# A change to a kernel

A Trainium2 kernel in Tile. Each change is traced through the code before it is run; then its result is given, and at the end why.

## The inputs

From the reference program:

~~~python
D_MODEL = 1024
BATCH = 1
SEQ = 512
DEPTH = 2
DEC_BATCH = 1
DEC_SEQ = 256
PAST_LEN = 128
GRID_W = 64
CHUNK = 128
A_WIDTH = D_MODEL // 2
A_GROUPS = 4
A_GROUP_DIM = A_WIDTH // A_GROUPS
NA_HEADS = 8
NA_HEAD_DIM = (D_MODEL - A_WIDTH) // NA_HEADS
NA_WIDTH = NA_HEADS * NA_HEAD_DIM
NA_KH_MAX = 8
NA_KW = 16
DIFF_HEADS = 8
DIFF_HEAD_DIM = D_MODEL // DIFF_HEADS // 2
DIFF_WIDTH = DIFF_HEADS * 2 * DIFF_HEAD_DIM
D_FF = 4 * D_MODEL
Q_BLOCK = 128
LN_EPS = 1e-5
DEEPNORM_ALPHA = (2 * DEPTH) ** 0.25
DEEPNORM_BETA = (8 * DEPTH) ** -0.25
kernel_name = "hybrid_gmlp_natten_diffattn_encoder"
_first_inputs = setup_inputs
_narrow_inputs = setup_inputs
~~~

The reference program's inputs, by name, type and shape:

~~~text
x_prompt: float32 [1, 512, 1024]
x_sample: float32 [1, 256, 1024]
l0_w_in: float32 [1024, 2560]
l0_w_out: float32 [1024, 1024]
l0_gate_ln_g: float32 [512]
l0_gate_ln_b: float32 [512]
l0_w_spatial: float32 [4, 128, 128]
l0_b_spatial: float32 [4, 128]
l0_na_rpb: float32 [8, 15, 31]
l0_ln1_g: float32 [1024]
l0_ln1_b: float32 [1024]
l0_w_ff1: float32 [1024, 4096]
l0_w_ff2: float32 [4096, 1024]
l0_ln2_g: float32 [1024]
l0_ln2_b: float32 [1024]
l1_w_in: float32 [1024, 3072]
l1_w_out: float32 [1024, 1024]
l1_lambda_q1: float32 [64]
l1_lambda_k1: float32 [64]
l1_lambda_q2: float32 [64]
l1_lambda_k2: float32 [64]
l1_subln_g: float32 [128]
l1_ln1_g: float32 [1024]
l1_ln1_b: float32 [1024]
l1_w_ff1: float32 [1024, 4096]
l1_w_ff2: float32 [4096, 1024]
l1_ln2_g: float32 [1024]
l1_ln2_b: float32 [1024]
~~~

## The kernel

This version passes the check below. Lines that stand in the diff are not repeated here, as marked.

~~~python
import math
from contextlib import ExitStack
import numpy as np
import concourse.bass as bass
import concourse.tile as tile
from concourse import mybir
from concourse.masks import make_identity
F32 = mybir.dt.float32
F32R = mybir.dt.float32r
AF = mybir.ActivationFunctionType
ALU = mybir.AluOpType
P = 128
D = 1024
NK = 8
NP, NS = 512, 256
NT = NP + NS
TT = NT // P
HALF = NT // 2
NHEAD = 8
DH = 64
GRID_W = 64
KW = 16
RPB_R, RPB_C = 15, 31
PADC = 48
DFF = 4096
EPS = 1e-5
# ... lines 27 to 32 stand in the diff
        nc = self.nc
# ... lines 34 to 41 stand in the diff
        self.ident = keep.tile([P, P], F32, name="ident")
# ... lines 43 to 56 stand in the diff
    def mm3(self, ps, lh, ll, rh, rl, start, stop):
        mm = self.nc.tensor.matmul
        mm(ps, lh, rh, start=start, stop=False)
        mm(ps, lh, rl, start=False, stop=False)
        mm(ps, ll, rh, start=False, stop=stop)
# ... lines 62 to 68 stand in the diff
        hi = pool.tile([P, D], F32R, tag="w", name=self.uid("wh"))
# ... lines 70 to 83 stand in the diff
        return t
    def col(self, vec, name):
        t = self.keep.tile([P, 1], F32, name=name)
        self.nc.sync.dma_start(t, bass.AP(tensor=vec.tensor, offset=vec.offset, ap=[[1, P], [1, 1]]))
        return t
    def norm(self, x, n, g, b):
        nc = self.nc
        c = n // 512
        st = self.stat(12)
        for i in range(c):
# ... lines 94 to 130 stand in the diff
        mn, sm, r = self.stat(), self.stat(), self.stat()
        nc.vector.tensor_tensor_reduce(out=p, in0=ps, in1=bneg, scale=1.0, scalar=3e38,
                                       op0=ALU.add, op1=ALU.min, accum_out=mn)
        nc.scalar.activation(p, p, AF.Exp, bias=mn, scale=-1.0, accum_out=sm)
        nc.vector.reciprocal(r, sm)
        return p, r
# ... lines 137 to 232 stand in the diff
                self.mm3(vps[t], self.xh[hf][:, k, cs], self.xl[hf][:, k, cs], wh, wl, k == 0, k == NK - 1)
        gg = self.row(pl, a["gate_g"], 512)
        gb = self.row(pl, a["gate_b"], 512)
# ... lines 236 to 300 stand in the diff
        nc.gpsimd.memset(mask, 0.0)
        for i in range(2):
            rows = slice(i * 64, i * 64 + 64)
            nc.gpsimd.affine_select(out=mask[rows, :48], in_=mask[rows, :48], pattern=[[1, 48]],
                                    compare_op=ALU.is_ge, fill=BIG, base=KW // 2, channel_multiplier=-1)
            nc.gpsimd.affine_select(out=mask[rows, 16:], in_=mask[rows, 16:], pattern=[[-1, 48]],
                                    compare_op=ALU.is_ge, fill=BIG, base=KW // 2 - 1 - 16, channel_multiplier=1)
        n = NHEAD * RPB_R
        sm = pl.tile([P, D], F32, tag="raw", name="rpbs")[:, :P]
        nc.vector.memset(sm, 0.0)
        nc.sync.dma_start(sm[:n, PADC:PADC + RPB_C], a["rpb"])
        nc.vector.tensor_scalar(sm, sm, -1.0, None, op0=ALU.mult)
        dp = self.ctx.enter_context(self.tc.tile_pool(name="scr", bufs=1, space=bass.MemoryType.DRAM))
        scratch = dp.tile([n, GRID_W, P], F32, name="rpbpad")
        nc.sync.dma_start(scratch, sm[:n, None, :].to_broadcast([n, GRID_W, P]))
        return mask, scratch
# ... lines 317 to 394 stand in the diff
        W = 896
        al = pl.tile([P, W], F32, tag="tb", name=self.uid("al"))
# ... lines 397 to 443 stand in the diff
        for i in (1, 2):
            x = self.row(pl, a[f"lq{i}"], DH)
            y = self.row(pl, a[f"lk{i}"], DH)
            nc.vector.tensor_mul(x, x, y)
            s, e = self.stat(), self.stat()
            nc.vector.reduce_sum(s, x, axis=mybir.AxisListType.X)
            nc.scalar.activation(e, s, AF.Exp)
            es.append(e)
        lam = self.keep.tile([P, 1], F32, name="lam")
# ... lines 453 to 465 stand in the diff
        k, n = w.shape
        return c(w.reshape(NK, P, n // P, P).transpose(2, 1, 0, 3).reshape(n // P, P, NK * P))
    def vtiles(w):
        n = w.shape[1]
        return c(w.reshape(2, 4, P, n // 256, 256).transpose(3, 0, 2, 1, 4).reshape(n // 256, 2, P, 1024))
    def ktiles(w):
        return c(w.reshape(w.shape[0] // P, P, w.shape[1]))
    i = {k: np.asarray(v) for k, v in i.items()}
    x = np.concatenate([i["x_prompt"][0], i["x_sample"][0]], axis=0)
    w0, w1 = i["l0_w_in"], i["l1_w_in"]
    r = {
        "xt": c(x.T.reshape(NK, P, NT)),
        "x": c(x),
        "wv0": c(w0[:, 512:1024].reshape(4, 2, P, 512).transpose(0, 2, 1, 3).reshape(4, P, 1024)),
        "wf0": ftiles(np.concatenate([w0[:, :512], w0[:, 1024:2048]], axis=1)),
        "wva0": vtiles(w0[:, 2048:]),
        "wo0": ktiles(i["l0_w_out"]),
        "gate_g": i["l0_gate_ln_g"], "gate_b": i["l0_gate_ln_b"],
        "wsp": c(i["l0_w_spatial"].transpose(2, 0, 1).reshape(P, 512)),
        "bsp": c(i["l0_b_spatial"].reshape(512)),
        "rpb": c(i["l0_na_rpb"].reshape(NHEAD * RPB_R, RPB_C)),
        "wf1": ftiles(w1[:, :2048]),
        "wva1": vtiles(w1[:, 2048:]),
        "wo1": ktiles(i["l1_w_out"]),
        "subln_g": i["l1_subln_g"],
    }
    for n in (1, 2):
        r[f"lq{n}"], r[f"lk{n}"] = i[f"l1_lambda_q{n}"], i[f"l1_lambda_k{n}"]
    for l in range(2):
        r[f"ff1_{l}"] = ftiles(i[f"l{l}_w_ff1"])
        r[f"ff2_{l}"] = ktiles(i[f"l{l}_w_ff2"])
        for n in (1, 2):
            r[f"ln{n}{l}_g"], r[f"ln{n}{l}_b"] = i[f"l{l}_ln{n}_g"], i[f"l{l}_ln{n}_b"]
    return {k: c(v) for k, v in r.items()}
def kernel(**inputs):
    import concourse.bacc as bacc
    from concourse.bass_utils import run_bass_kernel_spmd
    nc = bacc.Bacc("TRN2", target_bir_lowering=False, num_devices=1, dynamic_dma_scratch_size=1024)
    arrays, args = {}, {}
    for name, v in host_layout(inputs).items():
        arrays[f"in_{name}_dram"] = v
        args[name] = nc.dram_tensor(f"in_{name}_dram", v.shape, mybir.dt.from_np(v.dtype), kind="ExternalInput").ap()
    outs = [nc.dram_tensor(f"out_{i}_dram", (n, D), F32, kind="ExternalOutput").ap() for i, n in enumerate((NP, NS))]
    with tile.TileContext(nc) as tc:
        trunk(tc, args, outs)
    r = run_bass_kernel_spmd(nc, [arrays], core_ids=[0])
    return r.results[0]["out_0_dram"].reshape(1, NP, D), r.results[0]["out_1_dram"].reshape(1, NS, D)
~~~

## The check

Each version is built for the chip and then run in the instruction-level simulator with its race detector on. The run must end, and the outputs must be finite and agree with the reference within bounds. A version can fail by a data race, a semaphore race, a deadlock, NaN or inf, wrong values, a read of memory that it has not written, or a refusal by the build. The simulator fills memory that was never written with NaN and refuses most reads of bytes that still belong to an earlier tile. Tile gives a tile its slot at its first write; tiles of one tag take their slots in the order in which the code first writes them, while other ready work may be reordered; a deadlock over slots is found when the kernel is built. The race detector takes semaphore waits and drains, with what follows from them, as order. Queue order serves between TensorE's matmuls and transposes, except in the row-tile case below; on another engine it does not order a compute instruction's write after an earlier compute instruction's read, whatever the distance. It also counts as data races, when nothing orders them, two engines on one PSUM bank and 32-partition quadrant, reads included; two matmuls from different row tiles of one tiling mode into one bank and quadrant; and two Pool instructions in which different Q7 cores both read or both write the same 16 partitions, the cores being counted from each operand's start partition. A wait on an engine's compute instruction covers its earlier compute instructions. Most reads of SBUF or PSUM bytes last written under another tensor's name are refused, padding included.

## Change 1, to the kernel above

~~~diff
--- before.py
+++ after.py
@@ -27,6 +27,24 @@
 ALPHA = 4.0 ** 0.25
 LAM_INIT = 0.8 - 0.6 * math.exp(-0.3)
 BIG = 1e30
+def flat(*lists):
+    return [q for l in lists for q in l]
+def weave(main, fill):
+    total_m, total_f = sum(c for c, _ in main), sum(c for c, _ in fill)
+    done, i = 0.0, 0
+    used = 0.0
+    for c, fn in main:
+        fn()
+        done += c
+        while i < len(fill) and used * total_m < done * total_f:
+            used += fill[i][0]
+            fill[i][1]()
+            i += 1
+    for _, fn in fill[i:]:
+        fn()
+def run(jobs):
+    for _, fn in jobs:
+        fn()
 class Trunk:
     def __init__(self, ctx, tc, a, outs):
         self.ctx, self.tc, self.nc, self.a, self.outs = ctx, tc, tc.nc, a, outs
@@ -34,8 +52,8 @@
         keep = ctx.enter_context(tc.tile_pool(name="keep", bufs=1))
         self.keep = keep
         self.psum = ctx.enter_context(
-            tc.tile_pool(name="psum", bufs=8, space=bass.MemoryType.PSUM))
-        self.small = ctx.enter_context(tc.tile_pool(name="small", bufs=12))
+            tc.tile_pool(name="psum", bufs=1, space=bass.MemoryType.PSUM))
+        self.small = ctx.enter_context(tc.tile_pool(name="small", bufs=1))
         self.xh = [keep.tile([P, NK, HALF], F32R, name=f"xh{h}") for h in range(2)]
         self.xl = [keep.tile([P, NK, HALF], F32R, name=f"xl{h}") for h in range(2)]
         self.nat = [keep.tile([P, D], F32, name=f"nat{t}") for t in range(TT)]
@@ -43,14 +61,18 @@
         make_identity(nc, self.ident)
         self.eps = keep.tile([P, 1], F32, name="eps")
         nc.vector.memset(self.eps, EPS)
+        self.half = keep.tile([P, 1], F32, name="half")
+        nc.vector.memset(self.half, -0.5)
         self.n = 0
+        self.ph = ""
+        self.turns = []
     def uid(self, s):
         self.n += 1
-        return f"{s}_{self.n}"
-    def bank(self):
-        return self.psum.tile([P, 512], F32, tag="ps", name=self.uid("ps"))
+        return f"{s}{self.ph}_{self.n}"
+    def bank(self, tag="ps"):
+        return self.psum.tile([P, 512], F32, tag=tag, name=self.uid(tag), bufs={"ps": 3, "pa": 5}[tag])
     def stat(self, w=1):
-        return self.small.tile([P, w], F32, tag=f"st{w}", name=self.uid("st"), bufs=16 if w == 1 else 4)
+        return self.small.tile([P, w], F32, tag=f"st{w}", name=self.uid("st"), bufs={1: 20, 2: 4, 12: 4}[w])
     def tok(self, t):
         h, o = divmod(t, 3)
         return h, slice(o * P, (o + 1) * P)
@@ -62,7 +84,7 @@
     def split(self, src, hi, lo):
         self.nc.scalar.copy(hi, src)
         self.nc.vector.tensor_sub(lo, src, hi.bitcast(F32))
-    def weights(self, pool, src, shape=None):
+    def weights(self, pool, src):
         nc = self.nc
         raw = pool.tile([P, D], F32, tag="raw", name=self.uid("raw"))
         nc.sync.dma_start(raw, src)
@@ -70,14 +92,19 @@
         lo = pool.tile([P, D], F32R, tag="w", name=self.uid("wl"))
         self.split(raw, hi, lo)
         return hi, lo
-    def ftile(self, ws, k):
-        return [w[:, k * P:(k + 1) * P] for w in ws]
-    def proj_half(self, ws, hf):
-        ps = self.bank()[:, :HALF]
-        for k in range(NK):
-            wh, wl = self.ftile(ws, k)
-            self.mm3(ps, wh, wl, self.xh[hf][:, k, :], self.xl[hf][:, k, :], k == 0, k == NK - 1)
-        return ps
+    def proj_half(self, ws, hf, evac, step=1):
+        box = {}
+        def q(k0):
+            def f():
+                if k0 == 0:
+                    box["ps"] = self.bank()[:, :HALF]
+                for k in range(k0, k0 + step):
+                    wh, wl = [w[:, k * P:(k + 1) * P] for w in ws()]
+                    self.mm3(box["ps"], wh, wl, self.xh[hf][:, k, :], self.xl[hf][:, k, :], k == 0, k == NK - 1)
+                if k0 + step == NK:
+                    evac(box["ps"])
+            return f
+        return [(489 * step, q(k)) for k in range(0, NK, step)]
     def row(self, pool, vec, n=D, tag="raw"):
         t = pool.tile([P, n], F32, tag=tag, name=self.uid("row"))
         self.nc.sync.dma_start(t, bass.AP(tensor=vec.tensor, offset=vec.offset, ap=[[0, P], [1, n]]))
@@ -94,37 +121,71 @@
             nc.vector.bn_stats(st[:, 6 * i:6 * i + 6], x[:, i * 512:(i + 1) * 512])
         mv = self.stat(2)
         nc.vector.bn_aggr(mv, st[:, :6 * c].rearrange("p (c s) -> p c s", s=6))
-        lg, rs = self.stat(), self.stat()
-        nc.scalar.activation(lg, mv[:, 1:2], AF.Ln, bias=self.eps, scale=1.0)
-        nc.scalar.activation(rs, lg, AF.Exp, scale=-0.5)
+        ve, rs = self.stat(), self.stat()
+        nc.vector.tensor_scalar(ve, mv[:, 1:2], EPS, None, op0=ALU.add)
+        nc.gpsimd.tensor_tensor(rs, ve, self.half, op=ALU.pow)
         nc.vector.scalar_tensor_tensor(x, x, mv[:, 0:1], g, op0=ALU.subtract, op1=ALU.mult)
         nc.vector.scalar_tensor_tensor(x, x, rs, b, op0=ALU.mult, op1=ALU.add)
     def turn(self, t):
         nc = self.nc
         hf, cs = self.tok(t)
-        for q in range(2):
-            ps = self.bank()
-            for j in range(4):
-                k = 4 * q + j
-                nc.tensor.transpose(ps[:, j * P:(j + 1) * P], self.nat[t][:, k * P:(k + 1) * P], self.ident)
-            self.split(ps.rearrange("p (k c) -> p k c", c=P),
-                       self.xh[hf][:, 4 * q:4 * q + 4, cs], self.xl[hf][:, 4 * q:4 * q + 4, cs])
-    def nat_slice(self, ws, act, first, finish=None):
-        nc = self.nc
+        def q(i):
+            def f():
+                ps = self.bank("pa")
+                for j in range(4):
+                    k = 4 * i + j
+                    nc.tensor.transpose(ps[:, j * P:(j + 1) * P], self.nat[t][:, k * P:(k + 1) * P], self.ident)
+                self.split(ps.rearrange("p (k c) -> p k c", c=P),
+                           self.xh[hf][:, 4 * i:4 * i + 4, cs], self.xl[hf][:, 4 * i:4 * i + 4, cs])
+            return f
+        return [(440, q(i)) for i in range(2)]
+    def nat_group(self, ws, act, t, nh, first, tag="ps"):
+        nc = self.nc
+        cs = slice(nh * 512, nh * 512 + 512)
+        ps = self.bank(tag)
+        w = ws()
+        for j in range(len(w)):
+            ah, al = act(j, t)
+            self.mm3(ps, ah, al, w[j][0][:, cs], w[j][1][:, cs], j == 0, j == len(w) - 1)
+        x = self.nat[t][:, cs]
+        if first:
+            nc.vector.scalar_tensor_tensor(x, x, ALPHA, ps, op0=ALU.mult, op1=ALU.add)
+        else:
+            nc.vector.tensor_add(x, ps, x)
+    def nat_quanta(self, ws, n, act, first):
+        return [(656 * n, lambda t=t, nh=nh: self.nat_group(ws, act, t, nh, first))
+                for t in range(TT) for nh in range(2)]
+    def nat_last(self, ws, act, first, finish):
         for t in range(TT):
             for nh in range(2):
-                cs = slice(nh * 512, nh * 512 + 512)
-                ps = self.bank()
-                for j in range(4):
-                    ah, al = act(j, t)
-                    self.mm3(ps, ah, al, ws[j][0][:, cs], ws[j][1][:, cs], j == 0, j == 3)
-                x = self.nat[t][:, cs]
-                if first:
-                    nc.vector.scalar_tensor_tensor(x, x, ALPHA, ps, op0=ALU.mult, op1=ALU.add)
-                else:
-                    nc.vector.tensor_add(x, ps, x)
-            if finish is not None:
-                finish(t)
+                self.nat_group(ws, act, t, nh, first)
+            finish(t)
+            if t >= 2:
+                run(self.turns.pop(0)) if self.turns else None
+    def finisher(self, g, b, out=False):
+        def f(t):
+            self.norm(self.nat[t], D, g, b)
+            if out:
+                dst = self.outs[0][t * P:(t + 1) * P, :] if t < 4 else self.outs[1][(t - 4) * P:(t - 3) * P, :]
+                self.nc.sync.dma_start(dst, self.nat[t])
+            else:
+                self.turns.append(self.turn(t))
+        return f
+    def first_ftiles(self, jobs):
+        for hf in range(2):
+            for j in jobs:
+                run(j[hf])
+                if self.turns:
+                    run(self.turns.pop(0))
+            while self.turns:
+                run(self.turns.pop(0))
+    def lazy(self, fn):
+        box = []
+        def get():
+            if not box:
+                box.append(fn())
+            return box[0]
+        return get
     def softmax_part(self, ps, bneg, pool, width):
         nc = self.nc
         p = pool.tile([P, 512], F32, tag="p", name=self.uid("p"))[:, :width]
@@ -137,96 +198,122 @@
     def scores(self, q, k, n, t):
         rows = slice(n * DH, n * DH + DH)
         ks, w = (slice(0, NP), NP) if t < 4 else (slice(NP, NT), NS)
-        ps = self.bank()[:, :w]
+        ps = self.bank("pa")[:, :w]
         cs = slice(t * P, (t + 1) * P)
         self.mm3(ps, q[rows, 0, cs], q[rows, 1, cs], k[rows, 0, ks], k[rows, 1, ks], True, True)
         return ps, w
-    def transposed(self, p, pool):
-        nc = self.nc
-        out = []
-        for kt in range(4):
-            ps = self.bank()
-            for t in range(4):
-                nc.tensor.transpose(ps[:, t * P:(t + 1) * P], p[t][:, kt * P:(kt + 1) * P], self.ident)
-            pt = pool.tile([P, 2, 512], F32R, tag="pt", name=self.uid("pt"))
-            self.split(ps, pt[:, 0, :], pt[:, 1, :])
-            out.append((kt, pt, 0, 512))
-        ps = self.bank()
-        for kt in range(2):
-            for t in range(2):
-                nc.tensor.transpose(ps[:, (2 * kt + t) * P:(2 * kt + t + 1) * P],
-                                    p[4 + t][:, kt * P:(kt + 1) * P], self.ident)
-        pt = pool.tile([P, 2, 512], F32R, tag="pt", name=self.uid("pt"))
-        self.split(ps, pt[:, 0, :], pt[:, 1, :])
-        out += [(4, pt, 0, 256), (5, pt, 256, 256)]
+    def attention(self, pl, prob, values, emit):
+        nc = self.nc
+        p, box = {}, {}
+        def s(t):
+            def f():
+                p[t] = prob(t)
+            return f
+        def tr(t):
+            def f():
+                if "pt" not in box:
+                    box["pt"] = [pl.tile([P, 4, NP], F32R, tag="pt", name=self.uid("pt")) for _ in range(2)]
+                    box["st"] = [pl.tile([P, 2, NS], F32R, tag="sp", name=self.uid("sp")) for _ in range(2)]
+                n = 4 if t < 4 else 2
+                c = (t if t < 4 else t - 4) * P
+                hi, lo = box["pt" if t < 4 else "st"]
+                ps = self.bank("pa")
+                for kt in range(n):
+                    nc.tensor.transpose(ps[:, kt * P:(kt + 1) * P], p[t][:, kt * P:(kt + 1) * P], self.ident)
+                self.split(ps[:, :n * P].rearrange("p (k c) -> p k c", c=P), hi[:, :, c:c + P], lo[:, :, c:c + P])
+            return f
+        def pv(prompt):
+            def f():
+                vh, vl, c0 = values()
+                vs = slice(c0, c0 + P)
+                hi, lo = box["pt" if prompt else "st"]
+                n, base, w = (4, 0, NP) if prompt else (2, 4, NS)
+                o = self.bank("pa")[:, :w]
+                for i in range(n):
+                    self.mm3(o, vh[:, base + i, vs], vl[:, base + i, vs], hi[:, i, :], lo[:, i, :], i == 0, i == n - 1)
+                emit(o, slice(0, NP) if prompt else slice(NP, NT))
+            return f
+        cs = self.cost_s
+        S = [(cs if t < 4 else cs / 2, s(t)) for t in range(TT)]
+        T = [(440 if t < 4 else 220, tr(t)) for t in range(TT)]
+        V = [(2600, pv(True)), (660, pv(False))]
+        return S, T, V
+    def qk_job(self, pool, src, scale, out):
+        nc = self.nc
+        ws = self.lazy(lambda: self.weights(pool, src))
+        def evac(hf):
+            def f(ps):
+                if "t" not in out:
+                    out["t"] = pool.tile([P, 2, NT], F32R, tag="h", name=self.uid("qk"))
+                hs = slice(hf * HALF, (hf + 1) * HALF)
+                hi, lo = out["t"][:, 0, hs], out["t"][:, 1, hs]
+                if scale is None:
+                    self.split(ps, hi, lo)
+                else:
+                    nc.scalar.activation(hi, ps, AF.Copy, scale=scale)
+                    nc.vector.scalar_tensor_tensor(lo, ps, scale, hi.bitcast(F32), op0=ALU.mult, op1=ALU.subtract)
+            return f
+        return ws, [self.proj_half(ws, hf, evac(hf)) for hf in range(2)]
+    def v_job(self, pool, src, out):
+        ws = self.lazy(lambda: [self.weights(pool, src[i]) for i in range(2)])
+        def q(t, k0):
+            def f():
+                hf, cs = self.tok(t)
+                if "v" not in out:
+                    out["v"] = [pool.tile([P, TT, 256], F32R, tag="v", name=self.uid("v")) for _ in range(2)]
+                if k0 == 0:
+                    out["ps"] = self.bank()[:, :256]
+                w = ws()
+                for k in range(k0, k0 + 4):
+                    wh, wl = [x.rearrange("p (k c) -> p k c", c=256)[:, k % 4, :] for x in w[k // 4]]
+                    self.mm3(out["ps"], self.xh[hf][:, k, cs], self.xl[hf][:, k, cs], wh, wl, k == 0, k == NK - 1)
+                if k0 == 4:
+                    self.split(out["ps"], out["v"][0][:, t, :], out["v"][1][:, t, :])
+            return f
+        return ws, [(1320, q(t, k0)) for t in range(TT) for k0 in (0, 4)]
+    def o_job(self, pool, src, tiles, first):
+        ws = self.lazy(lambda: [self.weights(pool, s) for s in src])
+        return ws, self.nat_quanta(ws, len(src), self.act_h(tiles), first)
+    def act_h(self, tiles):
+        return lambda j, t: (tiles()[j][:, 0, t * P:(t + 1) * P], tiles()[j][:, 1, t * P:(t + 1) * P])
+    def fillers(self, per_unit):
+        jobs = [(u, j) for u, js in enumerate(per_unit) for j in js]
+        out = [[] for _ in per_unit]
+        for i, (u, (ws, quanta)) in enumerate(jobs):
+            if i == 0:
+                out[u].append((0, ws))
+            if i + 1 < len(jobs):
+                out[u].append((0, jobs[i + 1][1][0]))
+            out[u] += flat(*quanta) if isinstance(quanta[0], list) else quanta
         return out
-    def weighted(self, pts, vh, vl, c0):
-        cs = slice(c0, c0 + P)
-        po = self.bank()
-        for i in range(4):
-            kt, pt, o, w = pts[i]
-            self.mm3(po, vh[:, kt, cs], vl[:, kt, cs], pt[:, 0, :], pt[:, 1, :], i == 0, i == 3)
-        so = self.bank()[:, :NS]
-        for i in range(2):
-            kt, pt, o, w = pts[4 + i]
-            self.mm3(so, vh[:, kt, cs], vl[:, kt, cs], pt[:, 0, o:o + w], pt[:, 1, o:o + w], i == 0, i == 1)
-        return (po, slice(0, NP)), (so, slice(NP, NT))
-    def qk(self, pool, hp, src, scale):
-        nc = self.nc
-        ws = self.weights(pool, src)
-        t = hp.tile([P, 2, NT], F32R, tag="h", name=self.uid("qk"))
-        for hf in range(2):
-            ps = self.proj_half(ws, hf)
-            hi, lo = t[:, 0, hf * HALF:(hf + 1) * HALF], t[:, 1, hf * HALF:(hf + 1) * HALF]
-            if scale is None:
-                self.split(ps, hi, lo)
-            else:
-                nc.scalar.activation(hi, ps, AF.Copy, scale=scale)
-                nc.vector.scalar_tensor_tensor(lo, ps, scale, hi.bitcast(F32), op0=ALU.mult, op1=ALU.subtract)
-        return t
-    def values(self, pool, hp, src):
-        ws = [self.weights(pool, src[i]) for i in range(2)]
-        vh = hp.tile([P, TT, 256], F32R, tag="h", name=self.uid("vh"))
-        vl = hp.tile([P, TT, 256], F32R, tag="h", name=self.uid("vl"))
-        for t in range(TT):
-            hf, cs = self.tok(t)
-            ps = self.bank()[:, :256]
-            for k in range(NK):
-                wh, wl = [w.rearrange("p (k c) -> p k c", c=256)[:, k % 4, :] for w in ws[k // 4]]
-                self.mm3(ps, self.xh[hf][:, k, cs], self.xl[hf][:, k, cs], wh, wl, k == 0, k == NK - 1)
-            self.split(ps, vh[:, t, :], vl[:, t, :])
-        return vh, vl
-    def act_h(self, tiles):
-        return lambda j, t: (tiles[j][:, 0, t * P:(t + 1) * P], tiles[j][:, 1, t * P:(t + 1) * P])
-    def finisher(self, g, b, out=False):
-        def f(t):
-            self.norm(self.nat[t], D, g, b)
-            if out:
-                dst = self.outs[0][t * P:(t + 1) * P, :] if t < 4 else self.outs[1][(t - 4) * P:(t - 3) * P, :]
-                self.nc.sync.dma_start(dst, self.nat[t])
-            else:
-                self.turn(t)
-        return f
-    def start(self):
-        nc, tc, a = self.nc, self.tc, self.a
-        with tc.tile_pool(name="m0", bufs=1, reuse_waits="tile") as m:
-            self.pools0(m)
-    def pools0(self, m):
+    def pipeline(self, mains, fills, lag=2):
+        for u, (S, T, V) in enumerate(mains):
+            main = []
+            for t in range(TT):
+                main.append(S[t])
+                if t >= lag:
+                    main.append(T[t - lag])
+            main += T[TT - lag:TT - 1] + [V[0], T[TT - 1], V[1]]
+            weave(main, fills[u])
+    def pool(self, name, bufs):
+        guard = self.tc.tile_pool(name=name, bufs=1, reuse_waits="tile")
+        m = guard.__enter__()
+        class Tagged:
+            def tile(s, shape, dt, tag, name):
+                return m.tile(shape, dt, tag=tag, name=name, bufs=bufs[tag])
+        return guard, Tagged()
+    def mix0(self):
         nc, a = self.nc, self.a
-        class Tagged:
-            def __init__(s, bufs):
-                s.bufs = bufs
-            def tile(s, shape, dt, tag, name):
-                return m.tile(shape, dt, tag=tag, name=name, bufs=s.bufs[tag])
-        pl = Tagged(dict(raw=3, w=12, h=11, p=4, pt=2, tb=1, b=1))
-        vps = [self.bank() for _ in range(TT)]
+        guard, pl = self.pool("m0", dict(raw=3, w=8, h=8, v=2, p=5, pt=2, sp=2, tb=2))
+        self.ph = "V"
+        vps = [self.bank("pa" if t < 4 else "ps") for t in range(TT)]
         for k in range(NK):
             xr = pl.tile([P, NT], F32, tag="h", name=self.uid("xr"))
             nc.sync.dma_start(xr, a["xt"][k])
+            if k % 2 == 0:
+                ws = self.weights(pl, a["wv0"][k // 2])
             for hf in range(2):
                 self.split(xr[:, hf * HALF:(hf + 1) * HALF], self.xh[hf][:, k, :], self.xl[hf][:, k, :])
-            if k % 2 == 0:
-                ws = self.weights(pl, a["wv0"][k // 2])
             wh, wl = [w[:, (k % 2) * 512:(k % 2) * 512 + 512] for w in ws]
             for t in range(TT):
                 hf, cs = self.tok(t)
@@ -236,65 +323,100 @@
         vg = [pl.tile([P, 3, 512], F32, tag="h", name=f"vg{h}") for h in range(2)]
         for t in range(TT):
             nc.scalar.activation(vg[t // 3][:, t % 3, :], vps[t], AF.Gelu_apprx_tanh)
-        for t in range(TT):
             self.norm(vg[t // 3][:, t % 3, :], 512, gg, gb)
         wsb = pl.tile([P, 1024], F32, tag="w", name="wsb")
         nc.sync.dma_start(wsb[:, :512], a["wsp"])
         bs = a["bsp"]
         nc.sync.dma_start(wsb[:, 512:], bass.AP(tensor=bs.tensor, offset=bs.offset, ap=[[0, P], [1, 512]]))
-        for t in range(TT):
-            nc.sync.dma_start(self.nat[t], a["x"][t * P:(t + 1) * P, :])
-        aT = []
-        for g in range(4):
-            ws = self.weights(pl, a["wf0"][g])
-            at = pl.tile([P, 2, NT], F32R, tag="h", name=self.uid("aT"))
-            us = []
-            for hf in range(2):
-                ps = self.proj_half(ws, hf)
-                u = pl.tile([P, 512], F32, tag="p", name=self.uid("u"))[:, :HALF]
-                nc.scalar.activation(u, ps, AF.Gelu_apprx_tanh)
-                us.append(u)
-            for hf in range(2):
+        self.ph = "U"
+        qs, ks, vs = [{} for _ in range(4)], [{} for _ in range(4)], [{} for _ in range(2)]
+        aT, bT = [], []
+        def qjob(p):
+            return self.qk_job(pl, a["wf0"][4 + p], -0.125, qs[p])
+        def kjob(p):
+            return self.qk_job(pl, a["wf0"][8 + p], None, ks[p])
+        def vjob(g):
+            return self.v_job(pl, a["wva0"][g], vs[g])
+        def ojob(i, n, tiles, first):
+            return self.o_job(pl, [a["wo0"][i + j] for j in range(n)], tiles, first)
+        us = {}
+        def ujob(g):
+            ws = self.lazy(lambda: self.weights(pl, a["wf0"][g]))
+            def evac(hf):
+                def f(ps):
+                    u = us[g, hf] = pl.tile([P, 512], F32, tag="p", name=self.uid("u"))[:, :HALF]
+                    self.gelu = nc.scalar.activation(u, ps, AF.Gelu_apprx_tanh)
+                return f
+            return ws, [self.proj_half(ws, hf, evac(hf)) for hf in range(2)]
+        def mixed(g, hf):
+            def f():
+                if hf == 0:
+                    aT.append(pl.tile([P, 2, NT], F32R, tag="h", name=self.uid("aT")))
+                at = aT[g]
                 cs = slice(hf * HALF, (hf + 1) * HALF)
-                mp = self.bank()[:, :HALF]
+                mp = self.bank("pa")[:, :HALF]
                 for j in range(3):
                     nc.tensor.matmul(mp[:, j * P:(j + 1) * P], vg[hf][:, j, g * P:(g + 1) * P],
                                      wsb[:, g * P:(g + 1) * P], start=True, stop=True)
                 mx = pl.tile([P, 512], F32, tag="p", name=self.uid("mx"))[:, :HALF]
                 bb = wsb[:, 512 + g * P:512 + (g + 1) * P][:, None, :].to_broadcast([P, 3, P])
                 nc.vector.tensor_add(mx.rearrange("p (j c) -> p j c", c=P), mp.rearrange("p (j c) -> p j c", c=P), bb)
-                nc.vector.tensor_mul(mx, mx, us[hf])
+                nc.vector.tensor_mul(mx, mx, us[g, hf])
                 self.split(mx, at[:, 0, cs], at[:, 1, cs])
-            aT.append(at)
+            return f
+        per = [[ujob(0)], [ujob(1)], [ujob(2)], [ujob(3)], [qjob(0), kjob(0)]]
+        per += [[vjob(0), ojob(0, 2, lambda: aT[:2], True)],
+                [ojob(2, 2, lambda: aT[2:4], False), qjob(1), kjob(1)],
+                [qjob(2)], [kjob(2), vjob(1)],
+                [qjob(3)], [kjob(3)],
+                [ojob(4, 1, lambda: bT[:1], False)], [ojob(5, 1, lambda: bT[1:2], False)]]
+        fills = self.fillers(per)
+        for g in range(4):
+            run(fills[g])
+            mixed(g, 0)()
+            mixed(g, 1)()
+        for t in range(TT):
+            nc.sync.dma_start(self.nat[t], a["x"][t * P:(t + 1) * P, :])
+        self.load_tables()
+        run(fills[4])
         mask, scratch = self.na_prepare(pl)
-        bT = []
-        for pr in range(4):
-            q = self.qk(pl, pl, a["wf0"][4 + pr], -0.125)
-            k = self.qk(pl, pl, a["wf0"][8 + pr], None)
-            if pr % 2 == 0:
-                vh, vl = self.values(pl, pl, a["wva0"][pr // 2])
-            if pr == 0:
-                wo = [self.weights(pl, a["wo0"][j]) for j in range(4)]
-                self.nat_slice(wo, self.act_h(aT), True)
-            out = pl.tile([P, 2, NT], F32R, tag="h", name=self.uid("bT"))
-            for n in range(2):
-                h = 2 * pr + n
-                bn = self.na_table(pl, mask, scratch, h)
-                ps_ = []
-                for t in range(TT):
-                    s, w = self.scores(q, k, n, t)
-                    m0 = 7 - 2 * (t if t < 4 else t - 4)
-                    p, r = self.softmax_part(s, bn[:, (m0 - 1) * GRID_W:(m0 - 1) * GRID_W + w], pl, w)
-                    nc.vector.tensor_scalar(p, p, r, None, op0=ALU.mult)
-                    ps_.append(p)
-                pts = self.transposed(ps_, pl)
-                rows = slice(n * DH, n * DH + DH)
-                for o, cs in self.weighted(pts, vh, vl, (pr % 2) * P):
-                    self.split(o[rows], out[rows, 0, cs], out[rows, 1, cs])
-            bT.append(out)
-        g, b = self.row(pl, a["ln10_g"], tag="w"), self.row(pl, a["ln10_b"], tag="w")
-        wo = [self.weights(pl, a["wo0"][4 + j]) for j in range(4)]
-        self.nat_slice(wo, self.act_h(bT), False, self.finisher(g, b))
+        mains = []
+        for h in range(8):
+            mains.append(self.na_unit(pl, h, qs, ks, vs, bT, mask, scratch))
+        self.pipeline(mains, fills[5:])
+        self.ph = "O0"
+        g, b = self.row(pl, a["ln10_g"]), self.row(pl, a["ln10_b"])
+        ws = self.lazy(lambda: [self.weights(pl, a["wo0"][6 + j]) for j in range(2)])
+        self.nat_last(ws, self.act_h(lambda: bT[2:]), False, self.finisher(g, b))
+        guard.__exit__(None, None, None)
+    def load_tables(self):
+        nc = self.nc
+        i = nc.scalar.add_instruction(mybir.InstLoadActFuncSet(
+            name=nc.get_next_instruction_name(), engine=mybir.EngineType.Activation, act_func_set_id=6))
+        return i
+    def na_unit(self, pl, h, qs, ks, vs, bT, mask, scratch):
+        nc = self.nc
+        pr, n = divmod(h, 2)
+        rows = slice(n * DH, n * DH + DH)
+        box = {}
+        self.cost_s = 650
+        def prob(t):
+            if t == 0:
+                self.ph = f"N{h}"
+                box["bn"] = self.na_table(pl, mask, scratch, h)
+            s, w = self.scores(qs[pr]["t"], ks[pr]["t"], n, t)
+            m0 = 7 - 2 * (t if t < 4 else t - 4)
+            p, r = self.softmax_part(s, box["bn"][:, (m0 - 1) * GRID_W:(m0 - 1) * GRID_W + w], pl, w)
+            nc.vector.tensor_scalar(p, p, r, None, op0=ALU.mult)
+            return p
+        def values():
+            vh, vl = vs[pr // 2]["v"]
+            return vh, vl, (pr % 2) * P
+        def emit(o, cs):
+            if len(bT) == pr:
+                bT.append(pl.tile([P, 2, NT], F32R, tag="h", name=self.uid("bT")))
+            self.split(o[rows], bT[pr][rows, 0, cs], bT[pr][rows, 1, cs])
+        return self.attention(pl, prob, values, emit)
     def na_prepare(self, pl):
         nc, a = self.nc, self.a
         mask = self.keep.tile([P, GRID_W], F32, name="mask")
@@ -317,78 +439,69 @@
     def na_table(self, pl, mask, scratch, h):
         nc = self.nc
         tb = pl.tile([P, 14 * GRID_W], F32, tag="tb", name=self.uid("tb"))
-        bn = pl.tile([P, 14 * GRID_W], F32, tag="b", name=self.uid("bn"))
         for i in range(2):
             src = bass.AP(tensor=scratch.tensor,
                           offset=scratch.offset + (h * RPB_R + 1 - i) * GRID_W * P + KW - 1 + PADC,
                           ap=[[P - 1, GRID_W], [GRID_W * P, 14], [1, GRID_W]])
             nc.sync.dma_start(tb[i * 64:(i + 1) * 64].rearrange("p (m j) -> p m j", j=GRID_W), src)
-        nc.vector.tensor_add(bn.rearrange("p (m j) -> p m j", j=GRID_W),
-                             tb.rearrange("p (m j) -> p m j", j=GRID_W),
-                             mask[:, None, :].to_broadcast([P, 14, GRID_W]))
-        return bn
+        tv = tb.rearrange("p (m j) -> p m j", j=GRID_W)
+        nc.vector.tensor_add(tv, tv, mask[:, None, :].to_broadcast([P, 14, GRID_W]))
+        return tb
     def ffn(self, layer, out):
-        with self.tc.tile_pool(name=f"f{layer}", bufs=1, reuse_waits="tile") as m:
-            self.ffn_in(m, layer, out)
-    def ffn_in(self, m, layer, out):
         nc, a = self.nc, self.a
-        class Tagged:
-            bufs = dict(raw=5, w=18, hd=14, tmp=2, sq=2)
-            def tile(s, shape, dt, tag, name):
-                return m.tile(shape, dt, tag=tag, name=name, bufs=s.bufs[tag])
-        pl = Tagged()
+        guard, pl = self.pool(f"f{layer}", dict(raw=5, w=18, hd=14, tmp=2, sq=2))
         w1, w2 = a[f"ff1_{layer}"], a[f"ff2_{layer}"]
-        def hidden(ws, hf):
-            ps = self.proj_half(ws, hf)
-            tmp = pl.tile([P, HALF], F32, tag="tmp", name=self.uid("tmp"))
-            sq = pl.tile([P, HALF], F32, tag="sq", name=self.uid("sq"))
-            hd = pl.tile([P, 2, HALF], F32R, tag="hd", name=self.uid("hd"))
-            nc.scalar.activation(tmp, ps, AF.Relu)
-            nc.scalar.activation(sq, tmp, AF.Square)
-            nc.vector.tensor_copy(hd[:, 0, :], sq)
-            nc.vector.tensor_sub(hd[:, 1, :], sq, hd[:, 0, :].bitcast(F32))
-            return hd
-        def ff1(s):
-            hid = {}
-            if s == 0:
-                ws = [self.weights(pl, w1[j]) for j in range(4)]
-                for hf in range(2):
-                    for j in range(4):
-                        hid[j, hf] = hidden(ws[j], hf)
-            else:
-                for j in range(4):
-                    ws = self.weights(pl, w1[4 * s + j])
-                    for hf in range(2):
-                        hid[j, hf] = hidden(ws, hf)
-            return hid
-        def ff2(s, hid):
-            def act(j, t):
+        def f_job(s, j, hid):
+            ws = self.lazy(lambda: self.weights(pl, w1[4 * s + j]))
+            def evac(hf):
+                def f(ps):
+                    tmp = pl.tile([P, HALF], F32, tag="tmp", name=self.uid("tmp"))
+                    sq = pl.tile([P, HALF], F32, tag="sq", name=self.uid("sq"))
+                    hd = pl.tile([P, 2, HALF], F32R, tag="hd", name=self.uid("hd"))
+                    nc.scalar.activation(tmp, ps, AF.Relu)
+                    nc.scalar.activation(sq, tmp, AF.Square)
+                    nc.vector.tensor_copy(hd[:, 0, :], sq)
+                    nc.vector.tensor_sub(hd[:, 1, :], sq, hd[:, 0, :].bitcast(F32))
+                    hid[j, hf] = hd
+                return f
+            return ws, [self.proj_half(ws, hf, evac(hf), 8) for hf in range(2)]
+        def act(hid):
+            def f(j, t):
                 hf, cs = self.tok(t)
                 return hid[j, hf][:, 0, cs], hid[j, hf][:, 1, cs]
-            ws = [self.weights(pl, w2[4 * s + j]) for j in range(4)]
-            fin = None
-            if s == 7:
+            return f
+        hids = [{} for _ in range(8)]
+        f1 = [[f_job(s, j, hids[s]) for j in range(4)] for s in range(8)]
+        f2w = [self.lazy(lambda s=s: [self.weights(pl, w2[4 * s + j]) for j in range(4)]) for s in range(8)]
+        self.ph = f"F{layer}0"
+        for ws, _ in f1[0]:
+            ws()
+        self.first_ftiles([q for _, q in f1[0]])
+        f1[1][0][0]()
+        for s in range(8):
+            self.ph = f"F{layer}{s + 1}"
+            if s < 7:
+                nxt = [ws for ws, _ in f1[s + 1][1:]] + [f2w[s]]
+                for j, (_, quanta) in enumerate(f1[s + 1]):
+                    nxt[j]()
+                    run(flat(*quanta))
+            self.ph = f"G{layer}{s}"
+            f2w[s]()
+            if s < 7:
+                if s < 6:
+                    f1[s + 2][0][0]()
+                run(self.nat_quanta(f2w[s], 4, act(hids[s]), s == 0))
+            else:
                 g, b = self.row(pl, a[f"ln2{layer}_g"]), self.row(pl, a[f"ln2{layer}_b"])
-                fin = self.finisher(g, b, out)
-            self.nat_slice(ws, act, s == 0, fin)
-        prev = ff1(0)
-        for s in range(1, 8):
-            cur = ff1(s)
-            ff2(s - 1, prev)
-            prev = cur
-        ff2(7, prev)
-    def diff(self):
-        with self.tc.tile_pool(name="m1", bufs=1, reuse_waits="tile") as m:
-            self.diff_in(m)
-    def diff_in(self, m):
+                self.nat_last(f2w[s], act(hids[s]), False, self.finisher(g, b, out))
+        guard.__exit__(None, None, None)
+    def mix1(self):
         nc, a = self.nc, self.a
-        class Tagged:
-            bufs = dict(raw=3, w=12, h=11, p=5, pt=2, tb=1, ones=1)
-            def tile(s, shape, dt, tag, name):
-                return m.tile(shape, dt, tag=tag, name=name, bufs=s.bufs[tag])
-        pl = Tagged()
+        guard, pl = self.pool("m1", dict(raw=3, w=8, h=8, v=2, p=6, pt=2, sp=2, tb=1))
+        self.ph = "D"
         lam = self.lam(pl)
-        ones = pl.tile([P, P], F32, tag="ones", name="ones")
+        ones = pl.tile([P, 512], F32, tag="p", name="ones")[:, :P]
+        ones = self.keep.tile([P, P], F32, name="ones")
         nc.vector.memset(ones, 1.0 / P)
         gcol = self.col(a["subln_g"], "gcol")
         nc.vector.tensor_scalar(gcol, gcol, 1.0 - LAM_INIT, None, op0=ALU.mult)
@@ -397,47 +510,81 @@
         nc.gpsimd.iota(al, pattern=[[1, W]], base=-384, channel_multiplier=-1,
                        allow_small_or_imprecise_dtypes=True)
         nc.scalar.activation(al, al, AF.Abs)
+        qs, ks, vs = [{} for _ in range(8)], [{} for _ in range(8)], [{} for _ in range(4)]
         aT = []
-        for h in range(NHEAD):
-            nc.scalar.activation(al, al, AF.Copy, scale=0.5)
-            q = self.qk(pl, pl, a["wf1"][h], -0.125)
-            k = self.qk(pl, pl, a["wf1"][8 + h], None)
-            if h % 2 == 0:
-                vh, vl = self.values(pl, pl, a["wva1"][h // 2])
-            if h == 4:
-                wo = [self.weights(pl, a["wo1"][j]) for j in range(4)]
-                self.nat_slice(wo, self.act_h(aT[:4]), True)
-            ps_ = []
-            for t in range(TT):
+        pend = []
+        def unit(h):
+            self.cost_s = 1300
+            def prob(t):
+                if t == 0:
+                    self.ph = f"D{h}"
+                    nc.scalar.activation(al, al, AF.Copy, scale=0.5)
                 c0 = 384 - P * (t if t < 4 else t - 4)
                 pp = []
                 for n in range(2):
-                    s, w = self.scores(q, k, n, t)
+                    s, w = self.scores(qs[h]["t"], ks[h]["t"], n, t)
                     pp.append(self.softmax_part(s, al[:, c0:c0 + w], pl, w))
                 (p1, r1), (p2, r2) = pp
                 nr = self.stat()
                 nc.vector.tensor_scalar(nr, r2, lam, None, op0=ALU.mult)
                 nc.vector.tensor_scalar(p2, p2, nr, None, op0=ALU.mult)
                 nc.vector.scalar_tensor_tensor(p1, p1, r1, p2, op0=ALU.mult, op1=ALU.subtract)
-                ps_.append(p1)
-            pts = self.transposed(ps_, pl)
-            out = pl.tile([P, 2, NT], F32R, tag="h", name=self.uid("aT"))
-            for o, cs in self.weighted(pts, vh, vl, (h % 2) * P):
+                if t == 1:
+                    while pend:
+                        pend.pop(0)()
+                return p1
+            def values():
+                return *vs[h // 2]["v"], (h % 2) * P
+            def emit(o, cs):
+                if len(aT) == h:
+                    aT.append(pl.tile([P, 2, NT], F32R, tag="h", name=self.uid("aT")))
+                out = aT[h]
                 w = cs.stop - cs.start
                 sq = pl.tile([P, 512], F32, tag="p", name=self.uid("sq"))[:, :w]
                 nc.scalar.activation(sq, o, AF.Square)
-                ms = self.bank()[:, :w]
-                nc.tensor.matmul(ms, ones, sq, start=True, stop=True)
-                nc.scalar.activation(sq, ms, AF.Ln, bias=self.eps, scale=1.0)
-                nc.scalar.activation(sq, sq, AF.Exp, scale=-0.5)
-                nc.vector.tensor_mul(sq, o, sq)
-                nc.scalar.activation(out[:, 0, cs], sq, AF.Copy, scale=gcol)
-                nc.vector.scalar_tensor_tensor(out[:, 1, cs], sq, gcol, out[:, 0, cs].bitcast(F32),
-                                               op0=ALU.mult, op1=ALU.subtract)
-            aT.append(out)
-        g, b = self.row(pl, a["ln11_g"], tag="w"), self.row(pl, a["ln11_b"], tag="w")
-        wo = [self.weights(pl, a["wo1"][4 + j]) for j in range(4)]
-        self.nat_slice(wo, self.act_h(aT[4:]), False, self.finisher(g, b))
+                def rms():
+                    ms = self.bank("pa")[:, :w]
+                    nc.tensor.matmul(ms, ones, sq, start=True, stop=True)
+                    nc.scalar.activation(sq, ms, AF.Ln, bias=self.eps, scale=1.0)
+                    nc.scalar.activation(sq, sq, AF.Exp, scale=-0.5)
+                    nc.vector.tensor_mul(sq, o, sq)
+                    nc.scalar.activation(out[:, 0, cs], sq, AF.Copy, scale=gcol)
+                    nc.vector.scalar_tensor_tensor(out[:, 1, cs], sq, gcol, out[:, 0, cs].bitcast(F32),
+                                                   op0=ALU.mult, op1=ALU.subtract)
+                pend.append(rms)
+            return self.attention(pl, prob, values, emit)
+        def qjob(h):
+            return self.qk_job(pl, a["wf1"][h], -0.125, qs[h])
+        def kjob(h):
+            return self.qk_job(pl, a["wf1"][8 + h], None, ks[h])
+        def vjob(g):
+            return self.v_job(pl, a["wva1"][g], vs[g])
+        def ojob(g):
+            return self.o_job(pl, [a["wo1"][2 * g + j] for j in range(2)], lambda: aT[2 * g:2 * g + 2], g == 0)
+        per = [[qjob(0), kjob(0)]]
+        for h in range(8):
+            js = []
+            if h % 2 == 0:
+                js.append(vjob(h // 2))
+            elif h >= 3:
+                js.append(ojob((h - 3) // 2))
+            if h < 7:
+                js += [qjob(h + 1), kjob(h + 1)]
+            per.append(js)
+        fills = self.fillers(per)
+        qj, kj = per[0]
+        self.first_ftiles([qj[1], kj[1]]) if False else None
+        lead = [q for q in fills[0] if q[0] == 0]
+        run(lead)
+        self.first_ftiles([qj[1], kj[1]])
+        self.pipeline([unit(h) for h in range(8)], fills[1:])
+        while pend:
+            pend.pop(0)()
+        self.ph = "O1"
+        g, b = self.row(pl, a["ln11_g"]), self.row(pl, a["ln11_b"])
+        ws = self.lazy(lambda: [self.weights(pl, a["wo1"][6 + j]) for j in range(2)])
+        self.nat_last(ws, self.act_h(lambda: aT[6:]), False, self.finisher(g, b))
+        guard.__exit__(None, None, None)
     def lam(self, pl):
         nc, a = self.nc, self.a
         es = []
@@ -453,13 +600,14 @@
         nc.vector.tensor_sub(lam, es[0], es[1])
         nc.vector.tensor_scalar(lam, lam, LAM_INIT, None, op0=ALU.add)
         return lam
-def trunk(tc, a, outs, stop=9):
+def trunk(tc, a, outs):
     with ExitStack() as ctx:
         t = Trunk(ctx, tc, a, outs)
-        t.start()
-        t.ffn(0, False)
-        t.diff()
-        t.ffn(1, True)
+        with tc.manual_schedule(engines={mybir.EngineType.PE}):
+            t.mix0()
+            t.ffn(0, False)
+            t.mix1()
+            t.ffn(1, True)
 def host_layout(i):
     c = np.ascontiguousarray
     def ftiles(w):
~~~

### Trace

**1. Hunks in order.**
- Helpers `flat`, `weave`, `run` set the emission order.
- Pools: PSUM becomes `ps` 3 and `pa` 5 banks; `stat` becomes 20/4/4 slots; `half` is added.
- `weights`, `proj_half`: same products, but lazy weights and closures.
- `norm`: Ln/Exp becomes a Vector add and a GpSimd `pow`.
- `turn`, `nat_group`, `nat_last`, `finisher`: `turn` takes `pa`, and turns are deferred.
- `scores`, `attention`, `qk_job`, `v_job`, `o_job`, `fillers`, `pipeline`: tags `h`, `v`, `pt`, `sp`, `p`.
- `mix0`: tags raw 3, w 8, h 8, v 2, p 5, pt 2, sp 2, tb 2. `load_tables` is added and `na_table` works in place.
- `ffn`: same tags, new order.
- `mix1`: v 2, p 6, `ones` in keep, and the delayed `rms`.
- `trunk`: `manual_schedule(engines={PE})`, so TensorE keeps the order as written.

**2. PSUM count.** 3 + 5 = 8 banks, the whole of PSUM. The first projection holds four `pa` and two `ps`, and both fit. `mixed` and the u jobs come later, after the gelu reads free the banks.

**3. SBUF in m0.** raw 12288 + w 32768 + h 49152 + v 12288 + p 10240 + pt 16384 + sp 4096 + tb 7168 = 144384 bytes. The keep pool has xh and xl 49152, nat 24576, ident 512, ones 512, mask 256, plus small columns; `stat` adds about 1 KiB. The total is near 221000 against 229376 less a small scratch. It fits with more than 5 KiB to spare. m1 and the ffn pools are no larger.

**4. norm.** `ve` is written by Vector from `mv` plus EPS, and `rs` is `ve ** half` with `half` = -0.5, written by memset at start. Operands are SBUF, so GpSimd may read them. The value is the same inverse root. Whether GpSimd's `pow` is accepted, the Trainium skill does not say.

**5. Tag h in mix0.** The xr tiles die after their splits. Then vg0, vg1, aT0..3, q0, k0 make 8 of 8. bT0 comes after vg0 and vg1 are dead. In unit 1, q1 and k1 follow the aT0/aT1 reader, `ojob(0, 2, ...)`. In unit 3 the live ones are q1, k1, bT0, bT1, q2, k2: six. This closes.

**6. Tag p in mix1.** Can the delayed `rms` starve it? At t = 1 of the next unit, sqA, sqB, p1 of t0, and both p tiles of t1 are live: 5 of 6. In `pa`, two `o` banks wait for `rms`, leaving three for scores and `ms`. `while pend: pend.pop(0)()` closes this. The first `ones`, on tag `p`, is never written and so takes no slot.

**7. Values of unit 0 in mix0.** Is `vs[0]` complete before its first use? The main costs are S: 4×650 + 2×325 = 3250, T: 4×440 + 2×220 = 2200, V: 2600 + 660 = 3260, together 8710. Before V0, 5230 is done. The fillers total 15840 + 12×1312 = 31584, so `weave` has emitted up to 18965 by then, past the 15840 of the v job. The values are complete. In mix1 unit 0 the same sum gives 8480/11960 × 31488 = 22326, also past 15840.

**8. Tag v across units.** `v_job` takes two tiles, `out["v"] = [pool.tile([P, TT, 256], F32R, tag="v", ...) for _ in range(2)]`, and `v=2`. Is the old pair dead before the new pair's first write? The readers go through `vs[pr // 2]["v"]`, with `pr, n = divmod(h, 2)`. So `vs[0]` is read in units 0 to 3, and `vs[1]` in units 4 to 7.

`per` has five entries before the pipeline. `fills[5:]` then gives unit 0: v0, o; unit 1: o, q1, k1; unit 2: q2; unit 3: `[kjob(2), vjob(1)]`. So `vjob(1)` is woven into unit 3, whose own V0 and V1 still read `vs[0]`. In mix1 the v jobs come in even units, after the previous pair's last unit, so the overlap is mix0's alone.

**9. Unit 3 by hand.** Filler costs: k2 2×8×489 = 7824, v1 12×1320 = 15840, total 23664. Main order: S0 S1 S2 T0 S3 T1 S4 T2 S5 T3 T4 V0 T5 V1.
- After T4 done = 5230, giving a target of 14209. Emitted: k2 (7824), then five v quanta (14424): t0 both halves, t1 both halves, t2 first half.
- `out["ps"] = self.bank()[:, :256]` at each `k0 == 0` has taken three `ps` banks, for t0, t1, t2.
- V0 runs its matmuls into `pa`, then done = 7830, target 21273. Six more quanta go out, to 22344: t2 second half, t3 both, t4 both, t5 first half.
- Only then come T5 and V1.

**10. Does t3 get a bank?** The tag has 3 banks. t0's bank is freed by `self.split(out["ps"], out["v"][0][:, t, :], out["v"][1][:, t, :])`. That split is the first write of the new v tiles, so it needs slots. Both are held by `vs[0]`, whose last reads are V1's: `vh[:, base + i, vs]` and `vl[:, base + i, vs]` with `base` = 4. `vh` is read in V1 as well as `vl`, so neither slot is free after V0.

V1 stands later on TensorE than t3's first matmul. Other engines may be reordered, but TensorE is under `manual_schedule`, so V1 cannot be moved forward. The cycle is: t3's matmul waits for a `ps` bank; the bank waits for t0's split; the split waits for a v slot; the slot waits for V1; V1 waits behind t3's matmul.

**11. Can an escape exist?** t1's and t2's banks wait on splits into the same unplaced tiles, so they do not come free either. V1 and T5 use `pa`, which gives `ps` nothing. k2's banks are already counted as free, and any delay there only worsens the state. The cycle holds by slot arithmetic, whatever the timing.

**12. Other places.** `na_table` in place reads and writes the same elements. Two `tb` slots cover adjacent units. `pt` and `sp` each have two slots for one hi/lo pair; the next unit's first T follows this unit's V reads on TensorE, so its copies can wait for them. The weight lookahead in unit 0 peaks at 4 + 4 = 8 of `w`. In `ffn`, `hd` holds at most 8 from slice s, and six more before slice s is consumed. The next slice asks for 8, which is 16 against 14, so this must be tested.

**13. hd in ffn.** With s = 0, `hids[0]` has 8 tiles and `f1[1]` writes 8 more before slice 0's `nat_quanta`. The earlier code had the same order, `cur = ff1(s)` and then `ff2(s - 1, prev)`, with 14 slots, but TensorE was free to be reordered there. Here the two waiting half-projections, j = 3, hold two of the three `ps` banks. `nat_group` then has one bank left, and its reads go forward in order. hf 0 of `hids[0]` is last read at t = 2, which releases slots, so this does not lock.

**14. Weighing.** The `load_tables` instruction and GpSimd `pow` are a smaller risk of refusal by the build. The v-slot cycle in unit 3 of mix0 is certain on every schedule that keeps TensorE's written order. It should be met at build time, before any simulation. The forecast is a deadlock over slots.

Verdict before the run: it deadlocks (chance of passing: 7 in 100).

### Result

The version deadlocked.

~~~text
DeadlockException: Deadlock detected!
Tile whN5_435_2462 (needed by I-2464, InstTensorCopy from kernel.py::85) is waiting for a slot of tag 'w' of pool 'm0' (bufs=8); all of that tag's slots are held by whN3_322_1879, whN3_325_1885, whN3_351_1993, whN4_385_2258, wlN3_323_1880, wlN3_326_1886, wlN3_352_1994, wlN4_386_2259.
Tile vN3_353_1997 (needed by I-2031, InstTensorCopy from kernel.py::85) is waiting for a slot of tag 'v' of pool 'm0' (bufs=2); all of that tag's slots are held by vN0_131_892, vN0_132_893.
Tile rowO0_592_3060 (needed by I-3061, InstDMACopy from kernel.py::110) is waiting for a slot of tag 'raw' of pool 'm0' (bufs=3); all of that tag's slots are held by rawN5_434_2460, rawN6_483_2663, rowO0_591_3058.
Tile tbN6_477_2647 (needed by I-2648, InstDMACopy from kernel.py::446) is waiting for a slot of tag 'tb' of pool 'm0' (bufs=2); all of that tag's slots are held by tbN4_378_2240, tbN5_428_2444.
Tile psN3_373_2145 (needed by I-2146, InstMatmult from kernel.py::81) is waiting for a slot of tag 'ps' of pool 'psum' (bufs=3); all of that tag's slots are held by psN3_355_1999, psN3_363_2052, psN3_370_2098.
If the tiles on a line above must be live at the same time, raise bufs= for their tag or give some of them another tag.
  line 657, in kernel: with tile.TileContext(nc) as tc:
~~~

## Trying a fix

Steps 8 to 10 found this. `vN3_353` waits on `vN0_131` and `vN0_132`; `psN3_373`, t3's bank, waits on `psN3_355`, `psN3_363` and `psN3_370`, the banks of t0 to t2. `vjob(1)` must follow unit 3's V1 yet precede unit 4's values.

~~~diff
--- before.py
+++ after.py
@@ -368,6 +368,6 @@
         per += [[vjob(0), ojob(0, 2, lambda: aT[:2], True)],
                 [ojob(2, 2, lambda: aT[2:4], False), qjob(1), kjob(1)],
-                [qjob(2)], [kjob(2), vjob(1)],
-                [qjob(3)], [kjob(3)],
+                [qjob(2)], [kjob(2)],
+                [vjob(1), qjob(3)], [kjob(3)],
                 [ojob(4, 1, lambda: bT[:1], False)], [ojob(5, 1, lambda: bT[1:2], False)]]
         fills = self.fillers(per)
~~~

Unit 3's V1 now precedes every new v matmul. Unit 4's fill totals 23664; before V0 the target is 14209, giving eleven v quanta, beyond the eight V0 needs. Before V1 the target is 21273, so all twelve stand. Tag `h` peaks at seven in unit 5, and `w` needs six for v1 and q3. The `pow`, the table load and later slot cycles remain risks. Chance of passing: 77 in 100.

The patched version passed the check.

The run confirms the cure: v1 is now woven after V1 of unit 3, the program builds and the outputs agree, though it was not run on a chip. It keeps the tags and `manual_schedule`, and gives up only v1's overlap with unit 3's attention. `mix1` needs no such move. In the forecast, "Before V1 the target is 21273" is false: that is the target after V0, and T5 lifts it to about 21871. All twelve quanta are out either way. The sentence "`vjob(1)` must follow unit 3's V1" is stricter than the fault: with three `ps` banks, only the quanta from t3 on must stand behind that V1.

## Why change 1 failed

The slot rule decides the case: a tile takes its slot at its first write, and a held slot comes free only after its last access, here by the last reader. Under `manual_schedule` that reader must not stand on TensorE behind work that waits for the slot. Before the change `values` drew on tag `h` with eleven slots, and TensorE's order was not fixed by hand.

On a chip. The build stops while the instructions are being ordered, so no program exists and nothing reaches a chip.

The trace in hindsight. The verdict before the run was right. Steps 8 to 10 decided it, and the costs in step 9 recount correctly.

Step 13 is false in "hold two of the three `ps` banks": the only reader of that bank is `nc.scalar.activation(tmp, ps, AF.Relu)`, which writes `tmp`, not `hd`. With two `tmp` and two `sq` slots, both waiting halves can leave their banks, so "one bank left" falls with it. Its finding of no lock stands, as the patched version keeps that code and passes.

The patched version also keeps `load_tables` and the `pow` call, which settles for this check the refusal doubts of steps 4 and 14. No second fault showed.

To carry over. When projection work is interleaved into an attention unit and TensorE order is fixed by hand, check that the new tiles' first write does not need a slot whose last reader stands later on TensorE than more projections than the tag has PSUM banks.
